# A change to a kernel

A Trainium2 kernel in Tile for eight cores. Each change is traced through the code before it is run; then its result is given, and at the end why.

## The inputs

From the reference program:

~~~python
D_MODEL = 1024
BATCH = 1
SEQ = 256
DEPTH = 2
CHUNK = 64
QBLK = 128
N_ATTN_HEADS = 8
ATTN_HEAD_DIM = 64
N_IDX_HEADS = 8
IDX_HEAD_DIM = 64
TOPK_MAX = 256
N_GLA_HEADS = 4
GLA_HEAD_K = 64
GLA_HEAD_V = 128
GLA_GATE_RANK = 16
GLA_GATE_TAU = 16.0
D_FF = 2816
PLE_DIM = 256
EPS = 1e-6
ATTN_W = N_ATTN_HEADS * ATTN_HEAD_DIM
IDX_Q_W = N_IDX_HEADS * IDX_HEAD_DIM
GLA_K_W = N_GLA_HEADS * GLA_HEAD_K
GLA_V_W = N_GLA_HEADS * GLA_HEAD_V
SPLIT_SIZES = (ATTN_W, ATTN_W, ATTN_W, IDX_Q_W, IDX_HEAD_DIM, N_IDX_HEADS,
               GLA_K_W, GLA_K_W, GLA_V_W, GLA_V_W, GLA_GATE_RANK, D_MODEL, D_MODEL)
W_IN = 5720
kernel_name = "hybrid_dsa_gla_macaron_ple"
_drawn_inputs = setup_float32
def setup_float32(seed: int = 0) -> dict:
    key = jax.random.key(0)
    ks = jax.random.split(key, 24)
    nrm = lambda k, shape, fan: jax.random.normal(k, shape, jnp.float32) * (fan ** -0.5)
    gain = lambda k, shape: 1.0 + 0.01 * jax.random.normal(k, shape, jnp.float32)
    L = DEPTH
    return {
        "x": jax.random.normal(ks[0], (BATCH, SEQ, D_MODEL), jnp.float32),
        "p": jax.random.normal(ks[1], (DEPTH, BATCH, SEQ, PLE_DIM), jnp.float32),
        "w_in": nrm(ks[2], (L, D_MODEL, W_IN), D_MODEL),
        "gla_gate_w2": nrm(ks[3], (L, GLA_GATE_RANK, GLA_K_W), GLA_GATE_RANK),
        "gla_gate_b": 0.1 * jax.random.normal(ks[4], (L, GLA_K_W), jnp.float32),
        "gla_norm": gain(ks[5], (L, GLA_HEAD_V)),
        "w_branch_a": nrm(ks[6], (L, ATTN_W, D_MODEL), ATTN_W),
        "w_branch_b": nrm(ks[7], (L, GLA_V_W, D_MODEL), GLA_V_W),
        "w_out": nrm(ks[8], (L, D_MODEL, D_MODEL), D_MODEL),
        "norm_ff1": gain(ks[9], (L, D_MODEL)),
        "norm_mix": gain(ks[10], (L, D_MODEL)),
        "norm_ff2": gain(ks[11], (L, D_MODEL)),
        "norm_ple": gain(ks[12], (L, D_MODEL)),
        "ff1_w_gate": nrm(ks[13], (L, D_MODEL, D_FF), D_MODEL),
        "ff1_w_up": nrm(ks[14], (L, D_MODEL, D_FF), D_MODEL),
        "ff1_w_down": nrm(ks[15], (L, D_FF, D_MODEL), D_FF),
        "ff2_w_gate": nrm(ks[16], (L, D_MODEL, D_FF), D_MODEL),
        "ff2_w_up": nrm(ks[17], (L, D_MODEL, D_FF), D_MODEL),
        "ff2_w_down": nrm(ks[18], (L, D_FF, D_MODEL), D_FF),
        "ple_w_proj": nrm(ks[19], (L, PLE_DIM, D_MODEL), PLE_DIM),
        "ple_w_gate": nrm(ks[20], (L, D_MODEL, D_MODEL), D_MODEL),
        "norm_final": gain(ks[21], (D_MODEL,)),
    }
def setup_float32(seed=0):
    import zlib
    import numpy as np
    out = dict(_drawn_inputs(seed))
    spreads = {}
    factors = {'gla_gate_b': 3.043,
     'gla_norm': 8.0,
     'norm_ff1': 4.909,
     'norm_mix': 3.511,
     'norm_ff2': 8.0,
     'norm_ple': 8.0,
     'norm_final': 5.49}
    for name, (base, spread) in spreads.items():
        noise = np.random.default_rng([zlib.crc32(name.encode()), seed]).standard_normal(out[name].shape)
        drawn = base * np.exp(spread * noise) if base else spread * noise
        out[name] = __import__('jax').numpy.asarray(drawn.astype(out[name].dtype))
    for name, factor in factors.items():
        out[name] = (out[name] * factor).astype(out[name].dtype)
    return out
def setup_inputs():
    return {k: jnp.asarray(v).astype(jnp.bfloat16) for k, v in setup_float32(0).items()}
~~~

## The kernel

This version passes the check below. Parts that the changes do not touch are left out, as marked.

~~~python
import ml_dtypes
import numpy as np
import concourse.bass as bass
from concourse import mybir
BF = mybir.dt.bfloat16
FP = mybir.dt.float16
F32 = mybir.dt.float32
I32 = mybir.dt.int32
AF = mybir.ActivationFunctionType
OP = mybir.AluOpType
AX = mybir.AxisListType
G = [list(range(8))]
ALL = ("core_a", "core_b", "hbm")
L, S, D, R8, NR = 2, 256, 1024, 8, 32
FT = D // 128
DFF = 352
KT = ((0, 128), (128, 128), (256, 96))
EPS = 1e-6
NEG = -1.0e30
INADM = -2.0e30
O_AQ, O_AK, O_AV, O_IQ, O_IK, O_IW = 0, 512, 1024, 1536, 2048, 2112
O_GQ, O_GK, O_GV, O_GR, O_GA, O_MA, O_MB = 2120, 2376, 2632, 3144, 3656, 3672, 4696
# ... lines 23 to 41 left out
    same = (s // 64) == (t // 64)
# ... lines 43 to 62 left out
def kernel(tc, ins, outs):
# ... lines 64 to 71 left out
    with tc.sbuf_pool(name="const", bufs=1) as cp, tc.sbuf_pool(name="wts", bufs=2) as wp, \
            tc.sbuf_pool(name="act", bufs=1) as ap, tc.psum_pool(name="ps", bufs=7) as pp, tc.psum_pool(name="wps", bufs=1) as wpp:
        def ps(name):
            return pp.tile([128, 512], F32, name=name, tag="ps")
        def T(shape, dt, name, bufs=None):
            return ap.tile(shape, dt, name=name, tag=name, **({"bufs": bufs} if bufs else {}))
        xrow = cp.tile([32, D], BF, name="xrow")
        xall = wp.tile([128, 2, D], BF, name="xall", tag="pg", bufs=1)
# ... lines 80 to 82 left out
        idb = cp.tile([128, 128], BF, name="idb")
# ... lines 84 to 86 left out
        NV = 4 * L + 1
        grow1 = cp.tile([L * 8, 128], BF, name="grow1")
# ... lines 89 to 92 left out
        def want(key, shape, bufs, parts):
            def alloc():
                if key not in Wt:
                    Wt[key] = wp.tile(shape, BF, name=key[0] + "_t", tag=key[0] if key[0] not in ("g1", "g2") else "g", bufs=bufs)
                return Wt[key]
            for fn in parts:
                queue.append((key, alloc, fn))
        def pump(anchor, n):
            for _ in range(min(n, len(queue))):
                _, alloc, fn = queue.pop(0)
                last[0] = anchor
                t = alloc()
                for d in fn(t):
                    if anchor is not None:
                        tc.add_manual_dep(d.ins, anchor.ins.name, mybir.DependencyInfo(
                            mybir.DependencyClass.Sync, mybir.DependencyReason.DATA), reason="pace")
        last = [None]
        def W(key):
            while any(q[0] == key for q in queue):
                pump(last[0], 1)
            return Wt[key]
        def kp(ap_):
            return ap_.rearrange("(k p) f -> p k f", p=128)
        def ff_gu(l, f):
            def half(nm, off, k0):
                def fn(t):
                    return [nc.sync.dma_start(out=t[:, k0:k0 + 4, off:off + DFF],
                                              in_=kp(ins[f"{f}_w_{nm}"][l, :, :])[:, k0:k0 + 4, :])]
                return fn
            want(("gu", l, f), [128, 8, 2 * DFF], 3,
                 [half("gate", 0, 0), half("gate", 0, 4), half("up", DFF, 0), half("up", DFF, 4)])
        def ff_dn(l, f):
            src = ins[f"{f}_w_down"]
            want(("dn", l, f), [128, 3, D], 2, [
                lambda t: [nc.sync.dma_start(out=t[:, 0, :], in_=src[l, 0:128, :])],
                lambda t: [nc.sync.dma_start(out=t[:, 1, :], in_=src[l, 128:256, :])],
                lambda t: [nc.sync.dma_start(out=t[0:96, 2, :], in_=src[l, 256:352, :])]])
        def mix_idx(l):
            w = ins["w_in"]
            want(("wik", l), [128, 8, 136], 2, [lambda t: [
                nc.sync.dma_start(out=t[:, :, 64:136], in_=kp(w[l, :, O_IK:O_IK + 72]))]])
            want(("wiq", l), [128, 8, 512], 2, [
                (lambda k: lambda t: [nc.sync.dma_start(out=t[:, k:k + 4, :], in_=kp(w[l, :, O_IQ:O_IQ + 512])[:, k:k + 4, :])])(k)
                for k in (0, 4)])
        def mix_own(l):
            w = ins["w_in"]
            def cols(off, n, at, mul=None):
                m = n if mul is None else mul
                def fn(t):
                    return [nc.sync.dma_start(out=t[:, :, at:at + n], in_=kp(w[l, :, bass.ds(off, n)]))]
                return fn
# ... lines 144 to 158 left out
        def mix_out(l):
            want(("wo", l), [128, D], 2, [lambda t: [nc.sync.dma_start(out=t[:], in_=ins["w_out"][l, :, :])]])
        def ple(l):
            want(("pw", l), [128, 2, D], 1, [lambda t: [
                nc.sync.dma_start(out=t[:], in_=kp(ins["ple_w_proj"][l, :, :]))]])
            want(("pg", l), [128, 8, D], 1, [
                (lambda k: lambda t: [nc.sync.dma_start(out=t[:, k:k + 2, :], in_=kp(ins["ple_w_gate"][l, :, :])[:, k:k + 2, :])])(k)
                for k in (0, 2, 4, 6)])
# ... lines 167 to 176 left out
        epst = cp.tile([128, 1], F32, name="epst")
        nc.vector.memset(epst[:], EPS)
        one16 = cp.tile([128, 64], FP, name="one16")
        nc.vector.memset(one16[:], 1.0)
        mhalf = cp.tile([128, 2], F32, name="mhalf")
        nc.gpsimd.memset(mhalf[:], -0.5)
        pwarm = wpp.tile([128, 512], F32, name="pwarm")
        onesw = cp.tile([128, 512], BF, name="onesw")
        nc.vector.memset(onesw[:], 1.0 / D)
        onesm = onesw[:, 0:128]
        nrow = cp.tile([32, 128], BF, name="nrow")
        nc.vector.memset(nrow[:], 0.0)
        w2 = cp.tile([33, L, 64], BF, name="w2")
        nc.vector.memset(w2[:], 0.0)
        grow2 = cp.tile([(NV - L) * 8, 128], BF, name="grow2")
# ... lines 192 to 196 left out
        id16 = cp.tile([128, 128], FP, name="id16")
        idf = cp.tile([128, 128], F32, name="idf")
        c16 = cp.tile([128, 2, 512], FP, name="c16")
        c32 = cp.tile([128, 304], F32, name="c32")
        adm = cp.tile([32, 256], BF, name="adm")
        gaT = cp.tile([33, S], FP, name="gaT")
        nc.gpsimd.memset(gaT[:], 0.0)
        nc.gpsimd.memset(gaT[32:33, :], 1.0)
        prow = cp.tile([32, L, 256], BF, name="prow")
        sel16 = cp.tile([128, 32], FP, name="sel16")
        idn = cp.tile([32, 32], BF, name="idn")
        gnT = cp.tile([128, 32], F32, name="gnT")
        pT = cp.tile([128, 2 * L, NR], BF, name="pT")
        causal2, bmask = c32[:, 0:256], c32[:, 288:304]
        def late_loads(anchor):
            pump(anchor, 3)
            dep(nc.sync.dma_start(out=id16[:], in_=d_id[:, :]), anchor)
            dep(nc.sync.dma_start(out=c32[:], in_=d32[:, :]), anchor)
        def later_loads(anchor):
            dep(nc.sync.dma_start(out=c16[:], in_=d16[:, :].rearrange("p (b f) -> p b f", b=2)), anchor)
            dep(nc.sync.dma_start(out=adm[:], in_=dadm[bass.ds(pid, 1), :, :].rearrange("o p f -> (o p) f")), anchor)
            dep(nc.sync.dma_start(out=w2[0:16, :, :], in_=ins["gla_gate_w2"][:, :, :].rearrange("l k f -> k l f")), anchor)
            dep(nc.sync.dma_start(out=w2[32:33, :, :], in_=ins["gla_gate_b"][:, :].rearrange("(o l) f -> o l f", o=1)), anchor)
        def last_loads(anchor):
            dep(nc.sync.dma_start(out=prow[:], in_=ins["p"][:, 0, :, :].rearrange("l r f -> r l f")), anchor)
        def dep(d, anchor):
            tc.add_manual_dep(d.ins, anchor.ins.name, mybir.DependencyInfo(
                mybir.DependencyClass.Sync, mybir.DependencyReason.DATA), reason="pace")
        with tc.manual_schedule(engines={mybir.EngineType.PE, mybir.EngineType.Activation, mybir.EngineType.DVE, mybir.EngineType.Pool}):
            for _ in range(4):
                nc.tensor.matmul(pwarm[:], onesm, onesw[:], start=True, stop=True)
            gp1 = pp.tile([128, 1024], BF, name="gp", tag="ps")
            nc.tensor.transpose(gp1[:, 0:L * 8], grow1[:], idb[0:L * 8, 0:L * 8])
            gains = cp.tile([128, NV, 8], F32, name="gains")
            nc.vector.tensor_copy(gains[:, 0:L].rearrange("p a b -> p (a b)"), gp1[:, 0:L * 8])
            xts = []
            for i in range(2):
                for j in range(2):
                    xt = pp.tile([128, 1024], BF, name="xt", tag="ps")
# ... lines 236 to 239 left out
            for j in range(2):
                xp = pp.tile([128, 1024], BF, name="xp", tag="ps")
# ... lines 242 to 244 left out
            def setup_gains():
                gp2 = pp.tile([128, 1024], BF, name="gp", tag="ps")
                n2 = (NV - L) * 8
                nc.tensor.transpose(gp2[:, 0:n2], grow2[:], idb[0:n2, 0:n2])
                nc.tensor.transpose(gp2[:, 128:160], nrow[:], idb[0:32, 0:32])
                nc.vector.tensor_copy(gains[:, L:].rearrange("p a b -> p (a b)"), gp2[:, 0:n2])
                nc.vector.tensor_scalar(gnT[:], gp2[:, 128:160], 0.5, None, OP.mult)
            def setup_rest():
                nc.vector.tensor_copy(sel16[:], c32[:, 256:288])
                nc.vector.tensor_scalar(idn[:], idb[0:32, 0:32], NEG, None, OP.mult)
            def setup_p():
                ppp = pp.tile([128, 1024], BF, name="ppp", tag="ps")
                for k in range(2 * L):
                    nc.tensor.transpose(ppp[:, k * NR:(k + 1) * NR], prow[:, k // 2, (k % 2) * 128:(k % 2 + 1) * 128], idb[0:32, 0:32])
                nc.vector.tensor_copy(pT[:].rearrange("p a b -> p (a b)"), ppp[:, 0:2 * L * NR])
            XT = [128, 4, NR]
            PCS = ((0, 4), (4, 2), (6, 2))
            def flat(t):
                return t[:].rearrange("p a b -> p (a b)")
            def warm(n):
                for _ in range(n):
                    nc.tensor.matmul(pwarm[:], onesm, onesw[:], start=True, stop=True)
            cur = {}
            def scales(gi, irs=None):
                g2 = T([128, FT, NR], F32, "g2")
                nc.gpsimd.tensor_tensor(g2[:], gains[:, gi].unsqueeze(2).to_broadcast([128, FT, NR]),
                                        cur["rs"][:].unsqueeze(1).to_broadcast([128, FT, NR]), OP.mult)
                cur["g2"] = g2
                cur["irs"] = irs or inv_scale(cur["rs"])[0]
            def row_scale(xs, fill):
                sqs = [T(XT, BF, f"sq{j}") for j in range(2)]
                for j in range(2):
                    nc.scalar.activation(flat(sqs[j]), xs[j], AF.Square)
                fill()
                ss = ps("ss")
                for j in range(2):
                    for k in range(4):
                        nc.tensor.matmul(ss[:, 0:NR], onesm, sqs[j][:, k, :], start=(j + k == 0), stop=(j * 4 + k == FT - 1))
                return finish_scale(ss)
            def finish_scale(ss):
                ln = T([128, NR], F32, "ln")
                nc.scalar.activation(ln[:], ss[:, 0:NR], AF.Ln, bias=epst[:, 0:1])
                rs = T([128, NR], F32, "rs", 2)
                nc.scalar.activation(rs[:], ln[:], AF.Exp, scale=-0.5)
                return rs
            def inv_scale(rs):
                irs = T([128, NR], F32, "irs", 2)
                a = nc.vector.reciprocal(irs[:], rs[:])
                return irs, a
            def norm(ys, pool_sq=False, scale_first=False, fill=None, split=False):
                xg = [T(XT, FP, f"xg{j}") for j in range(2)]
                sq = [T(XT, BF, f"sq{j}") for j in range(2)]
                def gain(j):
                    y3 = ys[j].rearrange("p (a b) -> p a b", b=NR)
                    for a, b in ((0, 2), (2, 4)) if split and j == 0 else ((0, 4),):
                        nc.vector.tensor_tensor(xg[j][:, a:b], y3[:, a:b], cur["g2"][:, 4 * j + a:4 * j + b], OP.mult)
                def square(j):
                    if pool_sq and j == 1:
                        nc.scalar.preload_act_table_set("natural_log_exp_and_others")
                        nc.gpsimd.tensor_tensor(flat(sq[j]), ys[j], ys[j], OP.mult)
                    else:
                        nc.scalar.activation(flat(sq[j]), ys[j], AF.Square)
                for j in range(2):
                    for fn in ((square, gain) if scale_first else (gain, square)):
                        fn(j)
                ss = ps("ss")
                for j in range(2):
                    if fill and j == 0:
                        fill(0, xg)
                    for k in range(4):
                        nc.tensor.matmul(ss[:, 0:NR], onesm, sq[j][:, k, :], start=(j + k == 0), stop=(j * 4 + k == FT - 1))
                    if fill and j == 0:
                        fill(1, xg)
                return xg, finish_scale(ss)
            def factor(rs):
                f = T([128, NR], F32, "f")
                a = nc.vector.tensor_tensor(f[:], rs[:], cur["irs"][:], OP.mult)
                cur["rs"] = rs
                return f, a
            def keep(ys):
                xn = []
                for j in range(2):
                    t = T([128, 128], F32, f"x{j}", 2)
                    nc.vector.tensor_copy(t[:], ys[j])
                    xn.append(t)
                return xn
            class Block:
                def __init__(self, tiles, reduce):
                    self.n = len(PCS) if reduce else 0
                    self.red = [T([128, R8, n * NR], FP, f"red{j}", 2) for j, (_, n) in enumerate(PCS)] if reduce else []
                    self.dst = [t[:] for t in self.red] + tiles
                    self.cm = tc.collective(replica_groups=G, shared_outs=self.dst, sems=len(self.dst))
                    self.cc = self.cm.__enter__()
                def put(self, i, src, **kw):
                    inc = self.cc.remote_dma_broadcast_einops(self.dst[i], src, remote_sem=self.cc.sems[i], **kw)
                    self.cc.wait_inc(self.cc.sems[i], inc, acquire=[self.dst[i]])
                def send(self, i, src):
                    self.put(self.n + i, src, repeat="R p f -> S p R f")
                def scatter(self, j, src):
                    self.put(j, src, rearrange="R p S f -> S p R f")
                def close(self):
                    self.cm.__exit__(None, None, None)
            def ff_bufs():
                st = {"hT": [T([128, R8, n, NR], FP, f"hF{j}", 2) for j, n in enumerate((2, 2, 4))], "fall": T([128, R8, NR], F32, "fall", 2)}
                return st, [t[:].rearrange("p a b c -> p a (b c)") for t in st["hT"]] + [st["fall"][:]]
            def mix_bufs():
                st = {"hT": [T([128, R8, n, NR], FP, f"hF{j}", 2) for j, n in enumerate((2, 2, 4))], "ik": T([128, R8, NR], F32, "ik"),
                      "mall": T([32, R8, 256], BF, "mall"), "oall": T([128, R8, S], FP, "oall"), "oaall": T([64, R8, S], FP, "oaall")}
                h = [t[:].rearrange("p a b c -> p a (b c)") for t in st["hT"]]
                return st, [h[0], st["ik"][:], h[2], st["mall"][:], st["oall"][H], st["oaall"][:], h[1]]
            def end_bufs():
                t = wp.tile([32, R8, D], BF, name="ofin", tag="pg", bufs=1)
                return {"out": t}, [t[:, :, 512 * j:512 * j + 512] for j in range(2)]
            H = slice(64, 128)
            def advance(bufs):
                cur["blk"].close()
                cur["st"], tiles = bufs()
                cur["blk"] = Block(tiles, True)
            def reduce_rows(emit, xs, us, filler=None, nwarm=1):
                blk = cur["blk"]
                dst = blk.red
                srcs = [emit(j) for j in range(len(PCS))]
                for j in range(len(PCS)):
                    blk.scatter(j, srcs[j][0][:].rearrange("p s a b -> p s (a b)"))
                if us:
                    pump(srcs[-1][1], us)
                if filler is setup_rest:
                    later_loads(srcs[-1][1])
                ys = []
                for j in range(2):
                    y = ps("ysum")
                    ys.append(y)
                for f0, n in PCS:
                    c = slice((f0 % 4) * NR, (f0 % 4 + n) * NR)
                    nc.tensor.matmul(ys[f0 // 4][:, c], idf[:], xs[f0 // 4][:, c], start=(f0 % 4 == 0), stop=False, skip_group_check=True)
                if filler:
                    filler()
                warm(nwarm)
                for j, (f0, n) in enumerate(PCS):
                    c0 = (f0 % 4) * NR
                    for r in range(R8):
                        nc.tensor.matmul(ys[f0 // 4][:, c0:c0 + n * NR], id16[:], dst[j][:, r, :], start=False, stop=(r == R8 - 1),
                                         skip_group_check=True)
                return [y[:, 0:128] for y in ys]
            def evac(dst, pst, f0, nf, scale, eng):
                o = dst[:, :, f0:f0 + nf, :].rearrange("p s k r -> p k s r")
                i = pst[:, 0:nf * 256].rearrange("p (k s r) -> p k s r", k=nf, s=R8)
                for k in range(nf):
                    if eng == "act":
                        a = nc.scalar.activation(o[:, k], i[:, k], AF.Copy, scale=scale)
                    else:
                        a = nc.vector.tensor_scalar(o[:, k], i[:, k], scale, None, OP.mult)
                return a
            GROUPS = (((0, 2, "act"), (2, 2, "dve")), ((0, 1, "act"), (1, 1, "dve")), ((0, 1, "dve"), (1, 1, "act")))
            def partial(j, mm, scale):
                src = T([128, R8, PCS[j][1], NR], FP, f"asrc{j}")
                psts = [ps("pd") for _ in GROUPS[j]]
                if j == 0:
                    for b in range(2):
                        mm(psts[b][:, 0:256], 2 * b, (0, 1))
                for b, (f0, nf, eng) in enumerate(GROUPS[j]):
                    for kk in range(nf):
                        mm(psts[b][:, kk * 256:(kk + 1) * 256], PCS[j][0] + f0 + kk, (2,) if j == 0 and kk == 0 else (0, 1, 2))
                    a = evac(src, psts[b], f0, nf, scale, eng)
                return src, a
            def v3(t, n=256):
                return t[:, 0:n].rearrange("p (a b) -> p a b", b=NR)
            def ffn(l, f, ys, us, us2, gnext, bufs, nwarm, first=False, filler=None):
                gu = W(("gu", l, f))
                pt = {}
                def mms(w_, c, half, ks=None):
                    c0, cn = KT[c]
                    if (w_, c) not in pt:
                        pt[w_, c] = ps("pgu")
                    for k in ks or range(4 * half, 4 * half + 4):
                        nc.tensor.matmul(o3(pt[w_, c])[0:cn], gu[:, k, w_ * DFF + c0:w_ * DFF + c0 + cn], rhs(k),
                                         start=(k == 0), stop=(k == FT - 1))
                if first:
                    hall = wp.tile([128, 2, 4, S], FP, name="hall", tag="pw", bufs=1)
                    hF = [hall[:, j] for j in range(2)]
                    def evac_x(i, j, act):
                        o, x4 = hF[j][:, :, 128 * i:128 * i + 128], xts[2 * i + j][:, 0:512].rearrange("p (a b) -> p a b", a=4)
                        if act:
                            for k in range(4):
                                nc.scalar.activation(o[:, k], x4[:, k], AF.Copy, scale=gains[:, l, 4 * j + k:4 * j + k + 1])
                        else:
                            return nc.vector.tensor_tensor(o, x4, gains[:, l, 4 * j:4 * j + 4].unsqueeze(2).to_broadcast([128, 4, 128]),
                                                           OP.mult)
                    evac_x(0, 0, False)
                    evac_x(0, 1, True)
                    evac_x(1, 0, False)
                    evac_x(1, 1, False)
                    rhs = lambda k: hF[k // 4][:, k % 4, :]
                    o3 = lambda t: t[:, 0:256]
                    def early():
                        mms(0, 0, 0)
                        mms(0, 1, 0)
                    xs = keep(ys)
                    rs = row_scale(ys, early)
                    cur["rs"] = fr = rs
                    irs, fop = inv_scale(rs)
                else:
                    xg, rs = norm(ys, pool_sq=(f == "ff1"), split=True)
                    fr, fop = factor(rs)
                blk, fall = cur["blk"], cur["st"]["fall"]
                if first:
                    blk.send(0, fr[:])
                    late_loads(fop)
                else:
                    hT = cur["st"]["hT"]
                    for i, (j, a, b) in enumerate(((0, 0, 2), (0, 2, 4), (1, 0, 4))):
                        blk.send(i, xg[j][:, a:b].rearrange("p a b -> p (a b)"))
                    blk.send(3, fr[:])
                    rhs = lambda k: hT[k // 2][:, :, k % 2, :] if k < 4 else hT[2][:, :, k - 4, :]
                    o3 = v3
                pump(fop, us)
                if not first:
                    xs = keep(ys)
                nc.scalar.preload_act_table_set("silu_and_others")
                warm(nwarm)
                if f == "ff2" and l == 0:
                    setup_p()
                if not first:
                    scales(gnext)
                advance(bufs)
                fa = fall[:].rearrange("p a b -> p (a b)")
                aT = T([128, 3, S], FP, "aT")
                def gate(c, whole=True):
                    cn = KT[c][1]
                    sg = T([128, S], F32, f"sg{c}")
                    nc.vector.tensor_tensor(sg[0:cn, :], pt[0, c][0:cn, 0:256], fa[0:cn, :], OP.mult)
                    nc.scalar.activation(sg[0:cn, :], sg[0:cn, :], AF.Silu)
                    if whole:
                        nc.vector.tensor_tensor(sg[0:cn, :], sg[0:cn, :], fa[0:cn, :], OP.mult)
                    return sg
                def up(c, sg):
                    cn = KT[c][1]
                    nc.vector.scalar_tensor_tensor(aT[0:cn, c, :], pt[1, c][0:cn, 0:256], 1.0 / 16, sg[0:cn, :], OP.mult, OP.mult)
                if first:
                    mms(0, 2, 0)
                    for c in range(3):
                        mms(0, c, 1)
                    sgs = [gate(c, False) for c in range(3)]
                    for c in range(3):
                        cn = KT[c][1]
# ... lines 490 to 493 left out
                        if c == 0:
                            setup_gains()
                            scales(gnext, irs)
                else:
                    for ks in ((0, 1), (2, 3), (4, 5, 6, 7)):
                        mms(0, 0, 0, ks)
                        mms(1, 0, 0, ks)
                    sg0 = gate(0)
                    for half in range(2):
                        mms(0, 1, half)
                    up(0, sg0)
                    sg1 = gate(1)
                    for half in range(2):
                        mms(0, 2, half)
                    sg2 = gate(2)
                    for c, sgc in ((1, sg1), (2, sg2)):
                        for half in range(2):
                            mms(1, c, half)
                        up(c, sgc)
                nc.scalar.preload_act_table_set("natural_log_exp_and_others")
                dn = W(("dn", l, f))
                if f == "ff1":
                    wik = W(("wik", l))
                    nc.gpsimd.tensor_copy(wik[:, :, 0:64], wik[:, :, 64:128])
                def mm(o, ft, cs):
                    for c in cs:
                        cn = KT[c][1]
                        nc.tensor.matmul(o, dn[0:cn, c, ft * 128:(ft + 1) * 128], aT[0:cn, c, :], start=(c == 0), stop=(c == 2))
                if first:
                    nc.vector.tensor_copy(idf[:], id16[:])
                return reduce_rows(lambda j: partial(j, mm, 8.0), xs, us2, filler)
            def mixer(l, ys):
                blk, st_ = cur["blk"], cur["st"]
                send = blk.send
                hT, ik, mall, oall, oaall = (st_[n] for n in ("hT", "ik", "mall", "oall", "oaall"))
                wik, wiq = W(("wik", l)), W(("wiq", l))
                pik = ps("pik")
                def fill(j, xg):
                    if j == 0:
                        warm(1)
                    else:
                        for k in range(4):
                            nc.tensor.matmul(pik[:, 0:NR], wik[:, k, 0:128], xg[0][:, k, :], start=(k == 0), stop=False)
                xg, rs = norm(ys, scale_first=True, fill=fill)
                h = lambda k: xg[k // 4][:, k % 4, :]
                hTk = lambda k: hT[k // 2][:, :, k % 2, :] if k < 4 else hT[2][:, :, k - 4, :]
                ikl = T([128, NR], F32, "ikl")
                for k in range(4, FT):
                    nc.tensor.matmul(pik[:, 0:NR], wik[:, k, 0:128], h(k), start=False, stop=(k == FT - 1))
                xf = [T(XT, F32, f"xf{j}") for j in range(2)]
                iks = T([128, NR], F32, "f")
                def gained(j):
                    nc.vector.tensor_tensor(xf[j][:], ys[j].rearrange("p (a b) -> p a b", b=NR),
                                            gains[:, L + l, 4 * j:4 * j + 4].unsqueeze(2).to_broadcast(XT), OP.mult)
                gained(0)
                nc.vector.tensor_tensor(iks[:], pik[:, 0:NR], cur["irs"][:], OP.mult)
                gained(1)
                cur["rs"] = rs
                iop = nc.vector.tensor_tensor(ikl[:], iks[:], rs[:], OP.mult)
                hs = [T(XT, FP, f"h{j}") for j in range(2)]
                for j in range(2):
                    nc.vector.tensor_tensor(hs[j][:], xf[j][:], rs[:].unsqueeze(1).to_broadcast(XT), OP.mult)
                send(1, ikl[:])
                send(0, hs[0][:, 0:2].rearrange("p a b -> p (a b)"))
                send(6, hs[0][:, 2:4].rearrange("p a b -> p (a b)"))
                send(2, flat(hs[1]))
                scales(2 * L + l)
                pump(iop, 8 if l == 0 else 7)
                if l == 0:
                    last_loads(iop)
                win = W(("win", l))
                xs = keep(ys)
                piw = ps("piw")
                for k in range(FT):
                    for j in range(4):
                        nc.tensor.matmul(piw[32 * j:32 * j + 32, 0:8], h(k), wik[:, k, 128:136], start=(k == 0), stop=(k == FT - 1),
                                         tile_position=(0, 32 * j), skip_group_check=True)
                wsel = T([128, 16], F32, "wsel")
# ... lines 572 to 578 left out
                for pr in range(4):
                    for k in range(FT):
                        nc.tensor.matmul(piq[:, pr * NR:(pr + 1) * NR], wiq[:, k, pr * 128:(pr + 1) * 128], h(k),
                                         start=(k == 0), stop=(k == FT - 1))
                iq = T([128, 128], F32, "iq")
                nc.scalar.copy(iq[:], piq[:, 0:128])
# ... lines 585 to 587 left out
                warm(2)
                hR = T([128, FT, R8, NR], FP, "hR")
                pga, pq0, pq1 = ps("pga"), ps("pq"), ps("pq")
                def proj(pst, c0, n, ks, m0=0):
                    for k in ks:
                        nc.tensor.matmul(v3(pst)[0:n], win[:, k, c0:c0 + n], hTk(k), start=(k == 0), stop=(k == FT - 1))
                pI = ps("pI")
                def score(lhs, rhs, start, stop):
                    for g in range(2):
                        nc.tensor.matmul(pI[32 * g:32 * g + 32, 0:128], lhs, rhs[:, 128 * g:128 * g + 128], start=start, stop=stop,
                                         tile_position=(0, 32 * g), skip_group_check=True)
                score(idb[0:32, 0:32], adm[:], True, False)
                pscs = []
                for j in range(2):
# ... lines 602 to 655 left out
                def rows(b):
                    for k in range(FT):
                        nc.tensor.matmul(prw[:, b * 256:(b + 1) * 256], hR[:, k, 4 * b:4 * b + 4, :].rearrange("p a b -> p (a b)"),
                                         win[:, k, 256:512], start=(k == 0), stop=(k == FT - 1))
                E = T([128, 2, 512], F32, "E")
# ... lines 661 to 668 left out
                def gates(j, ks_):
                    for k in ks_:
                        nc.tensor.matmul(v3(pm[:, j * 256:(j + 1) * 256]), wm[:, k, 128 * j:128 * j + 128], hTk(k),
                                         start=(k == 0), stop=(k == FT - 1))
# ... lines 673 to 690 left out
                AT = T([128, 2, 128], FP, "AT")
                nmx, sm, rsm, ssq, rst = (T([128, 2], F32, n) for n in ("nmx", "sm", "rsm", "ssq", "rst"))
                P, PT = T([128, 384], FP, "P"), T([128, 384], FP, "PT")
# ... lines 694 to 702 left out
                def mask():
                    for b, o, n in qblk:
                        for r in range(4):
                            nc.tensor.matmul(pls[b][32 * r:32 * r + 32, 0:n], idn[:], mall[:, 4 * b + r, 0:n],
                                             start=False, stop=True, tile_position=(0, 32 * r), skip_group_check=True)
                def row_max():
                    for b, o, n in qblk:
                        nc.vector.tensor_reduce(nmx[:, b:b + 1], pls[b][:, 0:n], AX.X, OP.max, negate=True)
                def expo():
                    for b, o, n in qblk:
                        nc.scalar.activation(P[:, o:o + n], pls[b][:, 0:n], AF.Exp, bias=nmx[:, b:b + 1], accum_out=sm[:, b:b + 1])
                nc.scalar.copy(v[:], prv[:, :, 0:192])
                pks = pp.tile([128, 1024], FP, name="pks", tag="ps")
# ... lines 716 to 748 left out
                def inv_sum(b):
                    nc.vector.reciprocal(rsm[:, b:b + 1], sm[:, b:b + 1])
                def diag(b):
                    nc.vector.tensor_scalar(Dg[:, b, :], id16[:], rsm[:, b:b + 1], None, OP.mult)
                def spread(b):
                    c = slice(b * 128, (b + 1) * 128)
                    nc.tensor.matmul(prb[0:64, c], one16[:], Dg[:, b, :], start=True, stop=True)
                    nc.scalar.copy(rbc[:, c], prb[0:64, c])
                def square_sum(b):
                    nc.scalar.activation(junk[:], po[:, b * 128:(b + 1) * 128], AF.Square, scale=128.0 ** -0.5, accum_out=ssq[:, b:b + 1])
                inv_sum(1)
                diag(1)
                inv_sum(0)
                square_sum(0)
                square_sum(1)
                nc.gpsimd.tensor_scalar(ssq[:], ssq[:], EPS, None, OP.add)
                nc.gpsimd.tensor_tensor(rst[:], ssq[:], mhalf[:], OP.pow)
                nc.vector.tensor_copy(PT[:, 128:384], ppt1[:, 0:256])
                diag(0)
                nc.scalar.copy(PT[:, 0:128], ppt0[:, 0:128])
                spread(1)
                gates(0, range(6, 8))
                nc.tensor.matmul(pov[0:64, 128:256], v[:, 0, 0:64], PT[:, 128:256], start=True, stop=False)
                nc.tensor.matmul(pov[0:64, 128:256], v[:, 1, 0:64], PT[:, 256:384], start=False, stop=True)
                spread(0)
                nc.tensor.matmul(pov[0:64, 0:128], v[:, 0, 0:64], PT[:, 0:128], start=True, stop=True)
                for b in (1, 0):
                    c = slice(b * 128, (b + 1) * 128)
                    nc.vector.tensor_tensor(oasrc[:, c], pov[0:64, c], rbc[:, c], OP.mult)
                send(5, oasrc[:])
                for b in range(2):
                    nc.vector.scalar_tensor_tensor(ob[:, b, :], po[:, b * 128:b * 128 + 64], rst[:, b:b + 1], sgr[:, b, :], OP.mult, OP.mult)
                gates(1, range(5))
                pbt = pp.tile([128, 1024], FP, name="pbt", tag="ps")
                for b in range(2):
                    nc.tensor.transpose(pbt[64:128, b * 128:(b + 1) * 128], ob[:, b, :], id16[:])
                gates(1, range(5, 8))
                gop = nc.scalar.activation(osrc[H, :], pbt[H, 0:256], AF.Copy, scale=gnT[H, l:l + 1])
                send(4, osrc[H])
                advance(ff_bufs)
                nc.scalar.activation(thg[:], pm[:], AF.Tanh, scale=0.5)
                pump(gop, 4)
                nc.scalar.preload_act_table_set("natural_log_exp_and_others")
                m1 = [T([128, S], FP, f"m1{j}") for j in range(2)]
                warm(1)
                pya = ps("pya")
                for r in range(R8):
                    nc.tensor.matmul(pya[:, 0:256], wbr[0:64, r, :], oaall[:, r, :], start=(r == 0), stop=(r == R8 - 1))
                nc.vector.scalar_tensor_tensor(m1[0][:], thg[:, 0:256], 1.0, pya[:, 0:256], OP.add, OP.mult)
                pyb = ps("pyb")
                for r in range(R8):
                    nc.tensor.matmul(pyb[:, 0:256], wbr[H, r, :], oall[H, r, :], start=(r == 0), stop=(r == R8 - 1))
                nc.vector.scalar_tensor_tensor(m1[1][:], thg[:, 256:512], 1.0, pyb[:, 0:256], OP.add, OP.mult)
                src = [T([128, R8, n, NR], FP, f"asrc{j}") for j, (_, n) in enumerate(PCS)]
                pds = [ps("pd") for _ in range(4)]
                def gated(i, bs):
                    for b in bs:
                        for kk in range(2):
                            nc.tensor.matmul(pds[b][:, kk * 256:(kk + 1) * 256], wo[:, (2 * b + kk) * 128:(2 * b + kk + 1) * 128], m1[i][:],
                                             start=(i + kk == 0), stop=(i == 1), skip_group_check=True)
                gated(0, (0, 1, 2))
                def emit(j):
                    if j == 1:
                        gated(0, (3,))
                    bs = ((0, 1), (2,), (3,))[j]
                    gated(1, bs)
                    for i, b in enumerate(bs):
                        a = evac(src[j], pds[b], 2 * i, 2, 0.5, "dve" if b % 2 == 0 else "act")
                    return src[j], a
                return reduce_rows(emit, xs, 1 if l == 0 else 0, nwarm=3)
            def ple_proj(l):
                pw = W(("pw", l))
                ppe = ps("ppe")
                for ft in range(FT):
                    for k in range(2):
                        nc.tensor.matmul(ppe[:, ft * NR:(ft + 1) * NR], pw[:, k, ft * 128:(ft + 1) * 128], pT[:, 2 * l + k, :],
                                         start=(k == 0), stop=(k == 1))
                pe = T([128, 256], F32, "pe")
                nc.scalar.activation(pe[:], ppe[:, 0:256], AF.Copy, scale=0.5)
                cur["pe"] = pe
            def ple_stage(l, ys):
                pgw = W(("pg", l))
                pe = cur["pe"]
                pgts = [ps("pgt"), ps("pgt")]
                def part(i, hs, js):
                    for j in js:
                        for ft in range(4):
                            for k in range(4):
                                nc.tensor.matmul(pgts[j][:, ft * NR:(ft + 1) * NR],
                                                 pgw[:, 4 * i + k, (4 * j + ft) * 128:(4 * j + ft + 1) * 128],
                                                 hs[i][:, k, :], start=(i + ft + k == 0), stop=(i == 1 and k == 3),
                                                 skip_group_check=True)
                hs, rs = norm(ys, scale_first=True, fill=lambda j, hs: part(0, hs, (0,)) if j else None)
                part(0, hs, (1,))
                part(1, hs, (0, 1))
                nc.scalar.preload_act_table_set("silu_and_others")
                fr, _ = factor(rs)
                if l + 1 < L:
                    scales(l + 1)
                ths = []
                for j in range(2):
                    pgt = pgts[j]
                    th = T([128, 128], F32, f"th{j}")
                    nc.vector.tensor_tensor(th[:].rearrange("p (a b) -> p a b", b=NR), v3(pgt, 128),
                                            fr[:].unsqueeze(1).to_broadcast(XT), OP.mult)
                    nc.scalar.activation(th[:], th[:], AF.Tanh, scale=0.5)
                    ths.append(th)
                xn = []
                for j in range(2):
                    nc.vector.scalar_tensor_tensor(ths[j][:], ths[j][:], 1.0, pe[:, 128 * j:128 * j + 128], OP.add, OP.mult)
                for j in range(2):
                    t = T([128, 128], F32, f"xn{j}")
                    nc.vector.tensor_tensor(t[:], ys[j], ths[j][:], OP.add)
                    xn.append(t)
                warm(5)
                return xn
            ys = [t[:, 0:128] for t in xps]
            cur["st"] = {"fall": T([128, R8, NR], F32, "fall", 2)}
            cur["blk"] = Block([cur["st"]["fall"][:]], False)
            for l in range(L):
                ys = ffn(l, "ff1", ys, 3 if l == 0 else 8, 3 if l == 0 else 4, L + l, mix_bufs, 0 if l == 0 else 2, first=(l == 0), filler=setup_rest if l == 0 else None)
                ys = mixer(l, ys)
                ys = ffn(l, "ff2", ys, 5, 4, 3 * L + l, ff_bufs if l + 1 < L else (lambda: ({}, [])), l, filler=lambda: ple_proj(l))
                ys = [t[:] for t in ple_stage(l, ys)]
            cur["blk"].close()
            cur["st"], tiles = end_bufs()
            cur["blk"] = Block(tiles, False)
            xgs = [T(XT, F32, f"xf{j}") for j in range(2)]
            sqs = [T(XT, BF, f"sq{j}") for j in range(2)]
            nc.scalar.activation(flat(sqs[0]), ys[0], AF.Square)
            nc.scalar.preload_act_table_set("natural_log_exp_and_others")
            nc.vector.tensor_tensor(flat(sqs[1]), ys[1], ys[1], OP.mult)
            for j in range(2):
                nc.vector.tensor_tensor(xgs[j][:], ys[j].rearrange("p (a b) -> p a b", b=NR),
                                        gains[:, 4 * L, 4 * j:4 * j + 4].unsqueeze(2).to_broadcast(XT), OP.mult)
            ss = ps("ss")
            for k in range(FT):
                nc.tensor.matmul(ss[0:32, 0:1], sqs[k // 4][:, k % 4, :], onesm[:, 0:1], start=(k == 0), stop=(k == FT - 1))
            pfs = [ps("pf") for _ in range(4)]
            for k in range(FT):
                nc.tensor.transpose(pfs[k // 2][0:32, (k % 2) * 128:(k % 2 + 1) * 128], xgs[k // 4][:, k % 4, :], idf[:])
            rr = T([32, 2], F32, "rr")
            nc.scalar.activation(rr[:, 0:1], ss[0:32, 0:1], AF.Ln, bias=epst[0:32, 0:1])
            nc.scalar.activation(rr[:, 1:2], rr[:, 0:1], AF.Exp, scale=-0.5)
            orow = T([32, D], BF, "orow")
            for b in range(4):
                o, i = orow[:, 256 * b:256 * b + 256], pfs[b][0:32, 0:256]
                if b % 2 == 0:
                    nc.scalar.activation(o, i, AF.Copy, scale=rr[:, 1:2])
                else:
                    nc.vector.tensor_scalar(o, i, rr[:, 1:2], None, OP.mult)
            oall = cur["st"]["out"]
            for j in range(2):
                cur["blk"].send(j, orow[:, 512 * j:512 * j + 512])
            cur["blk"].close()
            for j in range(2):
                nc.sync.dma_start(out=out[0].rearrange("(a r) f -> r a f", r=32)[:, :, 512 * j:512 * j + 512],
                                  in_=oall[:, :, 512 * j:512 * j + 512])
~~~

## The check

Each version is built for the chip and then run in the instruction-level simulator with its race detector on. The run must end, and the outputs must be finite and agree with the reference within bounds. A version can fail by a data race, a semaphore race, a deadlock, NaN or inf, wrong values, a read of memory that it has not written, or a refusal by the build. The simulator fills memory that was never written with NaN and refuses most reads of bytes that still belong to an earlier tile. Tile gives a tile its slot at its first write; tiles of one tag take their slots in the order in which the code first writes them, while other ready work may be reordered; a deadlock over slots is found when the kernel is built.

## Change 1, to the kernel above

~~~diff
--- before.py
+++ after.py
@@ -281,17 +281,24 @@
                     for k in range(4):
                         nc.tensor.matmul(ss[:, 0:NR], onesm, sqs[j][:, k, :], start=(j + k == 0), stop=(j * 4 + k == FT - 1))
                 return finish_scale(ss)
-            def finish_scale(ss):
+            def finish_scale(ss, root=False):
+                rs = T([128, NR], F32, "rs", 2)
+                if root:
+                    rms = T([128, NR], F32, "irs", 2)
+                    nc.scalar.activation(rms[:], ss[:, 0:NR], AF.Sqrt, bias=epst[:, 0:1])
+                    nc.scalar.preload_act_table_set("silu_and_others")
+                    nc.vector.reciprocal(rs[:], rms[:])
+                    cur["rms"] = rms
+                    return rs
                 ln = T([128, NR], F32, "ln")
                 nc.scalar.activation(ln[:], ss[:, 0:NR], AF.Ln, bias=epst[:, 0:1])
-                rs = T([128, NR], F32, "rs", 2)
                 nc.scalar.activation(rs[:], ln[:], AF.Exp, scale=-0.5)
                 return rs
             def inv_scale(rs):
                 irs = T([128, NR], F32, "irs", 2)
                 a = nc.vector.reciprocal(irs[:], rs[:])
                 return irs, a
-            def norm(ys, pool_sq=False, scale_first=False, fill=None, split=False):
+            def norm(ys, pool_sq=False, scale_first=False, fill=None, split=False, root=False):
                 xg = [T(XT, FP, f"xg{j}") for j in range(2)]
                 sq = [T(XT, BF, f"sq{j}") for j in range(2)]
                 def gain(j):
@@ -315,7 +322,7 @@
                         nc.tensor.matmul(ss[:, 0:NR], onesm, sq[j][:, k, :], start=(j + k == 0), stop=(j * 4 + k == FT - 1))
                     if fill and j == 0:
                         fill(1, xg)
-                return xg, finish_scale(ss)
+                return xg, finish_scale(ss, root)
             def factor(rs):
                 f = T([128, NR], F32, "f")
                 a = nc.vector.tensor_tensor(f[:], rs[:], cur["irs"][:], OP.mult)
@@ -353,8 +360,8 @@
                 h = [t[:].rearrange("p a b c -> p a (b c)") for t in st["hT"]]
                 return st, [h[0], st["ik"][:], h[2], st["mall"][:], st["oall"][H], st["oaall"][:], h[1]]
             def end_bufs():
-                t = wp.tile([32, R8, D], BF, name="ofin", tag="pg", bufs=1)
-                return {"out": t}, [t[:, :, 512 * j:512 * j + 512] for j in range(2)]
+                ts = [wp.tile([32, R8, 256], BF, name="ofin", tag=t, bufs=n) for t, n in (("pg", 1), ("gu", 3), ("gu", 3), ("gu", 3))]
+                return {"out": ts}, [t[:] for t in ts]
             H = slice(64, 128)
             def advance(bufs):
                 cur["blk"].close()
@@ -510,7 +517,7 @@
                         for half in range(2):
                             mms(1, c, half)
                         up(c, sgc)
-                nc.scalar.preload_act_table_set("natural_log_exp_and_others")
+                nc.scalar.preload_act_table_set("natural_log_exp_and_others" if f == "ff1" else "sqrt_and_others")
                 dn = W(("dn", l, f))
                 if f == "ff1":
                     wik = W(("wik", l))
@@ -838,13 +845,12 @@
                                                  pgw[:, 4 * i + k, (4 * j + ft) * 128:(4 * j + ft + 1) * 128],
                                                  hs[i][:, k, :], start=(i + ft + k == 0), stop=(i == 1 and k == 3),
                                                  skip_group_check=True)
-                hs, rs = norm(ys, scale_first=True, fill=lambda j, hs: part(0, hs, (0,)) if j else None)
+                hs, rs = norm(ys, scale_first=True, fill=lambda j, hs: part(0, hs, (0,)) if j else None, root=True)
                 part(0, hs, (1,))
                 part(1, hs, (0, 1))
-                nc.scalar.preload_act_table_set("silu_and_others")
                 fr, _ = factor(rs)
                 if l + 1 < L:
-                    scales(l + 1)
+                    scales(l + 1, cur["rms"])
                 ths = []
                 for j in range(2):
                     pgt = pgts[j]
@@ -866,41 +872,38 @@
             cur["st"] = {"fall": T([128, R8, NR], F32, "fall", 2)}
             cur["blk"] = Block([cur["st"]["fall"][:]], False)
             for l in range(L):
-                ys = ffn(l, "ff1", ys, 3 if l == 0 else 8, 3 if l == 0 else 4, L + l, mix_bufs, 0 if l == 0 else 2, first=(l == 0), filler=setup_rest if l == 0 else None)
+                ys = ffn(l, "ff1", ys, 3 if l == 0 else 8, 3, L + l, mix_bufs, 0 if l == 0 else 2, first=(l == 0), filler=setup_rest if l == 0 else None)
                 ys = mixer(l, ys)
-                ys = ffn(l, "ff2", ys, 5, 4, 3 * L + l, ff_bufs if l + 1 < L else (lambda: ({}, [])), l, filler=lambda: ple_proj(l))
+                ys = ffn(l, "ff2", ys, 5 + l, 4, 3 * L + l, ff_bufs if l + 1 < L else (lambda: ({}, [])), l, filler=lambda: ple_proj(l))
                 ys = [t[:] for t in ple_stage(l, ys)]
             cur["blk"].close()
             cur["st"], tiles = end_bufs()
             cur["blk"] = Block(tiles, False)
             xgs = [T(XT, F32, f"xf{j}") for j in range(2)]
             sqs = [T(XT, BF, f"sq{j}") for j in range(2)]
-            nc.scalar.activation(flat(sqs[0]), ys[0], AF.Square)
-            nc.scalar.preload_act_table_set("natural_log_exp_and_others")
-            nc.vector.tensor_tensor(flat(sqs[1]), ys[1], ys[1], OP.mult)
             for j in range(2):
+                nc.scalar.activation(flat(sqs[j]), ys[j], AF.Square)
                 nc.vector.tensor_tensor(xgs[j][:], ys[j].rearrange("p (a b) -> p a b", b=NR),
                                         gains[:, 4 * L, 4 * j:4 * j + 4].unsqueeze(2).to_broadcast(XT), OP.mult)
             ss = ps("ss")
-            for k in range(FT):
-                nc.tensor.matmul(ss[0:32, 0:1], sqs[k // 4][:, k % 4, :], onesm[:, 0:1], start=(k == 0), stop=(k == FT - 1))
             pfs = [ps("pf") for _ in range(4)]
-            for k in range(FT):
-                nc.tensor.transpose(pfs[k // 2][0:32, (k % 2) * 128:(k % 2 + 1) * 128], xgs[k // 4][:, k % 4, :], idf[:])
+            def rows_of(ks):
+                for k in ks:
+                    nc.tensor.transpose(pfs[k // 2][0:32, (k % 2) * 128:(k % 2 + 1) * 128], xgs[k // 4][:, k % 4, :], idf[:])
+            for j in range(2):
+                for k in range(4 * j, 4 * j + 4):
+                    nc.tensor.matmul(ss[0:32, 0:1], sqs[j][:, k % 4, :], onesm[:, 0:1], start=(k == 0), stop=(k == FT - 1))
+                rows_of(range(4 * j, 4 * j + 2) if j == 0 else range(2, FT))
             rr = T([32, 2], F32, "rr")
-            nc.scalar.activation(rr[:, 0:1], ss[0:32, 0:1], AF.Ln, bias=epst[0:32, 0:1])
-            nc.scalar.activation(rr[:, 1:2], rr[:, 0:1], AF.Exp, scale=-0.5)
-            orow = T([32, D], BF, "orow")
+            nc.vector.tensor_scalar(rr[:, 0:1], ss[0:32, 0:1], EPS, None, OP.add)
+            nc.gpsimd.tensor_tensor(rr[:, 1:2], rr[:, 0:1], mhalf[0:32, 0:1], OP.pow)
             for b in range(4):
-                o, i = orow[:, 256 * b:256 * b + 256], pfs[b][0:32, 0:256]
+                orow = T([32, 256], BF, f"orow{b}")
                 if b % 2 == 0:
-                    nc.scalar.activation(o, i, AF.Copy, scale=rr[:, 1:2])
+                    nc.scalar.activation(orow[:], pfs[b][0:32, 0:256], AF.Copy, scale=rr[:, 1:2])
                 else:
-                    nc.vector.tensor_scalar(o, i, rr[:, 1:2], None, OP.mult)
-            oall = cur["st"]["out"]
-            for j in range(2):
-                cur["blk"].send(j, orow[:, 512 * j:512 * j + 512])
+                    nc.vector.tensor_scalar(orow[:], pfs[b][0:32, 0:256], rr[:, 1:2], None, OP.mult)
+                cur["blk"].send(b, orow[:])
             cur["blk"].close()
-            for j in range(2):
-                nc.sync.dma_start(out=out[0].rearrange("(a r) f -> r a f", r=32)[:, :, 512 * j:512 * j + 512],
-                                  in_=oall[:, :, 512 * j:512 * j + 512])
+            for b in range(4):
+                nc.sync.dma_start(out=out[0].rearrange("(a r) f -> r a f", r=32)[:, :, 256 * b:256 * b + 256], in_=cur["st"]["out"][b][:])
~~~

### Trace

Step 1. Inventory, in diff order.
- `finish_scale(ss, root=False)`: a new branch with `rms` on tag `irs` (2 buffers), `AF.Sqrt`, a silu preload, a DVE reciprocal into `rs`, and `cur["rms"]`.
- `norm`: passes `root` through.
- `end_bufs`: one [32, 8, 1024] tile on `pg` becomes four [32, 8, 256] tiles, one on `pg` and three on `gu`.
- `ffn`: the preload after SiLU is `sqrt_and_others` for ff2.
- `ple_stage`: `root=True`, its later silu preload gone, `scales(l + 1, cur["rms"])`.
- Main loop: ff1 `us2` for l=1 goes 4 to 3; ff2 `us` becomes 5 + l.
- Final norm: Square for both halves on ACT, matmuls and transposes interleaved, add on DVE and pow on Pool replace Ln and Exp.
- Output: four `orow{b}` tiles, four sends, four DMAs.

Step 2. Root arithmetic. `ss` holds the mean square, since `onesm` is 1/1024. `rms = sqrt(ss + EPS)` and `rs = 1/rms`, the same quantity as Exp(-0.5·Ln). The bias `epst[:, 0:1]` is a float32 pointer written at setup. Is Sqrt accurate enough? The Trainium skill's ScalarE page warns of a loose budget for sqrt but gives 58 ULP measured on [1,2), far below bf16 rounding of the operands. The reciprocal is on VectorE, as that page advises. Values agree.

Step 3. Table sets. ff2 runs its own `norm` (Ln, Exp) before `preload_act_table_set("silu_and_others")`, then the Silus, then the sqrt preload. After it, ACT executes Copy in `evac`, Copy in `ple_proj`, two Squares in `norm`, then Sqrt. Copy and Square are cheap filler functions; no Ln or Exp lies between. After Sqrt the silu preload precedes the two Tanh calls, the set under which Tanh already ran. For l=1 ff1, `square(1)` with `pool_sq` preloads the log/exp set before `finish_scale`. The mixer is reached through ff1, which still preloads log/exp. At the kernel's end no Ln or Exp remains, so the removed preload has no consumer. Closed.

Step 4. Does `rms` on tag `irs` overwrite a live value? Call the mixer's tile Z, written in `scales(2 * L + l)`; its last reader is `factor` in ff2. ff2's `scales(gnext)` then writes A in the other slot. In `ple_stage` the Sqrt writes B, taking Z's slot, after `factor` of ff2 read Z. `factor(rs)` in `ple_stage` reads `cur["irs"]`, still A, because only `scales` replaces it. Then `scales(1, B)` sets it to B. In l=1 ff1, `factor` reads B, and the next `scales` writes C into A's slot, already read. For l=1, B feeds only the reciprocal. No wait in this chain points to a later instruction.

Step 5. Is B the right inverse? `scales(l + 1, ...)` builds `g2` from `cur["rs"]`, which `factor` set to this `rs`, and B is its reciprocal partner. `irs or inv_scale(...)` already receives a tile in the first ffn call, so the truth test is a used form. `g2` has one buffer; its readers, the `gain` calls of `ple_stage`, precede the write. Moving `rs = T(...)` before `ln` changes no first write order within a tag.

Step 6. Engine order in `ple_stage`. PE: part(0,(0,)), the ss matmuls, part(0,(1,)), part(1). ACT: Square, Square, Sqrt, preload, Tanh. DVE: gains, reciprocal, `f`. The reciprocal waits on Sqrt, Sqrt on ss, ss on the squares; nothing of these waits on later DVE or PE work. No cycle.

Step 7. `end_bufs` slots. The generator gives tags pg, gu, gu, gu with bufs 1, 3, 3, 3, matching the `want` calls. Sizes: 8·256·2 = 4096 bytes against `gu` at 8·704·2 = 11264 and `pg` at 16384, so no slot grows. Four weight tiles use `gu`: slots 0, 1, 2, 0. The outputs take 1, 2, 0. Could a peer write slot 0 while `gu(1, ff2)` is still read? Its last reader is `mms(1, 2, 1)` in ff2, before `ple_stage`. The tiles are listed in `shared_outs=self.dst`, the same mechanism by which the old single tile waited for `pg` after its readers in `part`. Could queued weight pieces for these tags remain? `W(("gu", l, f))` and `W(("pg", l))` drain every piece of their keys before use, so the last ones are issued already.

Step 8. Semaphores and shapes. `Block(tiles, False)` has n = 0, four destinations and `sems=len(self.dst)` = 4. Sends use i = 0..3, each with its own semaphore and its own `acquire`. Source [32, 256] repeats into [32, 8, 256]. Every byte of each destination arrives. Each `orow{b}` is its own tile, so the next write does not touch a source still in flight. Total is 4·512 bytes, equal to the old `orow`.

Step 9. Pump counts. ff1 of l=1 issues one piece fewer and ff2 of l=1 one more. Queue composition is partly left out (mix_own, the want order). Any piece not yet pumped is pulled by `W`, whose loop runs before the tile is returned, with the previous anchor `last[0]`, an earlier instruction. Does the sixth piece in ff2 wait on a later release? The keys of layer 1 that reuse a slot of layer 0 find its readers behind by then: `pw(0)` was read in `ple_proj(0)`, `pg(0)` in `ple_stage(0)`. The `dn` tag has two buffers, and `dn(1, ff2)` follows `dn(0, ff2)`, read long before. No deadlock follows.

Step 10. Final matmuls. j=0: ss for k=0..3, then transposes k=0, 1 into `pfs[0]`. j=1: ss for k=4..7, then k=2..7 into `pfs[1]`, `pfs[2]`, `pfs[3]`. All eight are covered. Does a transpose inside the open ss group clear its bits? The Trainium skill's PSUM page says a clear covers one bank and the written quadrants; each `ps` tile is [128, 512] float32, a whole 2 KiB bank, so the ss bank is untouched. Five banks are needed of seven, and final `ys` lie in SBUF tiles `xn`.

Step 11. Final scale. DVE reads `ss[0:32, 0:1]` from PSUM and adds EPS into SBUF. Pool then reads `rr[:, 0:1]` and `mhalf[0:32, 0:1]`, both SBUF float32 [32, 1], with `mhalf` memset to -0.5. It writes `rr[:, 1:2]` = (mean + eps)^-0.5, with no PSUM operand, as GpSimd requires. ACT and DVE read that column afterwards; Tile tracks the dependency. `pfs[b]` columns 0:256 were filled by transposes 2b and 2b+1.

Step 12. Output DMAs. For b = 0..3 the columns 256b to 256b+256 cover 1024 once, with source and destination both [32, 8, 256], after `close()` and the acquires.

Step 13. Forecast. No fault was found. The riskiest new access is the remote write into former `gu` slots; `shared_outs=self.dst`, together with the drained `W(("gu", l, f))`, closes it. Residual risk lies in the unseen queue order and in the table set preload. The version is expected to pass.

Verdict before the run: it passes the check (chance of passing: 88 in 100).

### Result

The version passed the check.

## Why change 1 passed

A near version deadlocked:

~~~text
concourse.bass_interp.DeadlockException: Deadlock detected!
Tile ln_1297 (needed by I-1298, InstActivation from kernel.py::286) is waiting for a slot of tag 'ln' (without tag= or offset=, a tile's tag is its name) of pool 'act' (bufs=1); all of that tag's slots are held by ln_1203.
If the tiles on a line above must be live at the same time, raise bufs= for their tag or give some of them another tag.
Core 0, ins I-1300, InstActivation from kernel.py::294 deadlocked waiting for instruction I-1298, InstActivation from kernel.py::286 to complete in instruction I-1300
[cut]
~~~

From that version to this one:

~~~diff
--- before.py
+++ after.py
@@ -283,13 +283,14 @@
                 return finish_scale(ss)
             def finish_scale(ss, root=False):
+                rs = T([128, NR], F32, "rs", 2)
+                if root:
+                    rms = T([128, NR], F32, "irs", 2)
+                    nc.scalar.activation(rms[:], ss[:, 0:NR], AF.Sqrt, bias=epst[:, 0:1])
+                    nc.scalar.preload_act_table_set("silu_and_others")
+                    nc.vector.reciprocal(rs[:], rms[:])
+                    cur["rms"] = rms
+                    return rs
                 ln = T([128, NR], F32, "ln")
                 nc.scalar.activation(ln[:], ss[:, 0:NR], AF.Ln, bias=epst[:, 0:1])
-                rs = T([128, NR], F32, "rs", 2)
-                if root:
-                    nc.scalar.activation(ln[:], ss[:, 0:NR], AF.Sqrt, bias=epst[:, 0:1])
-                    nc.scalar.preload_act_table_set("silu_and_others")
-                    nc.vector.reciprocal(rs[:], ln[:])
-                    cur["rms"] = ln
-                    return rs
                 nc.scalar.activation(rs[:], ln[:], AF.Exp, scale=-0.5)
                 return rs
~~~

The risky place is the life of the inverse scale handed from the PLE stage of l=0 to ff1 of l=1. `scales(l + 1, cur["rms"])` makes that tile `cur["irs"]`. Its last reader is `factor(rs)` in the next ffn, which also needs the new `rs` from that ffn's `finish_scale`.

The near version wrote the Sqrt result into `ln`, tag `ln` with bufs=1, and set `cur["rms"] = ln`. The next `finish_scale` needs a new `ln` tile for its Ln. The slot frees only after `factor` reads the old tile, `factor` waits for the Exp into `rs`, and the Exp waits for the Ln. The message shows this: ln_1297, needed by I-1298, waits while ln_1203 holds the slot, and I-1300 waits for I-1298. Counted from the hunk header, line 286 of the near version is the Ln and line 294 the Exp. The message does not say which call wrote ln_1203, but the code leaves one choice: a `ln` tile of a call without `root` is read only by its own Exp, and the `rms` of l=1 is never carried on, so only the Sqrt tile of l=0 has a reader that comes after the next `ln`.

The line that prevents it is `rms = T([128, NR], F32, "irs", 2)`. In l=0 the mixer's tile was read by ff2's `factor`, so `rms` takes its slot while ff2's own `irs` stays live. In ff1 of l=1 no `irs` tile is allocated between the Ln and `factor`; the next one comes in `scales(gnext)`, after it.

The rule comes from the code and the message: a slot is freed only after its holder's last use, here the read in `factor`. Chip behaviour was not run.

The trace in hindsight. The forecast was right. Step 4 decided it: it followed `irs` through both layers and found that ff1 of l=1 reads B before the next write of that tag.

Step 6 is false in one order: "part(0,(0,)), the ss matmuls". `fill(1, xg)` runs after the j=0 matmuls, so PE issues four ss matmuls, then part(0,(0,)), then the other four. No cycle follows from the corrected order either.

Step 9 rests on the left-out queue order where it says that the slots which layer 1 keys reuse have already been read. The pass settles at the build the doubts about the pump counts, and in the simulator those about the remote writes into former `gu` slots.

To carry over. When a scratch tile becomes a value carried to a later stage, check whether the next allocation of its tag comes before the last read of the carried value, and whether that read depends on the new tile; with bufs=1 that is a deadlock.
